# A change to a kernel

A Trainium2 kernel in raw Bass. Each change is traced through the code before it is run; then its result is given, and at the end why.

## The inputs

From the reference program:

~~~python
D_MODEL = 1024
BATCH = 1
SEQ = 1024
DEPTH = 1
DEC_BATCH = 8
DEC_SEQ = 4
PAST_LEN = 1024
PAGE_SIZE = 128
A_HEADS = 8
A_HEAD_DIM = 64
A_ROT_DIM = A_HEAD_DIM // 4
A_PATTERNS = ((128, 1), (512, 4), (2048, 16))
A_MAX_WINDOW = 2048
A_WIDTH = A_HEADS * A_HEAD_DIM
B_HEADS = 8
B_NOPE_DIM = 64
B_ROPE_DIM = 32
B_V_DIM = 64
B_Q_LORA = 384
B_KV_LORA = 256
D_FF = 4 * D_MODEL
PLE_DIM = 256
ROPE_THETA = 500000.0
RMS_EPS = 1e-6
Q_BLOCK = 128
IN_SPLITS = (A_WIDTH, A_WIDTH, A_WIDTH, B_Q_LORA, B_KV_LORA, B_ROPE_DIM, D_MODEL, D_MODEL)
D_IN = sum(IN_SPLITS)
kernel_name = 'hybrid_dilated_mla_decoder_step'
_drawn_inputs = setup_inputs
def setup_inputs(seed: int = 0) -> dict:
    key = jax.random.key(seed)
    ks = jax.random.split(key, 26)
    n_pages = PAST_LEN // PAGE_SIZE
    n_used = DEC_BATCH * n_pages
    n_phys = (5 * n_used + 3) // 4
    wb = min(A_MAX_WINDOW, PAST_LEN)
    f32 = jnp.float32
    def nrm(k, shape, scale=1.0):
        return jax.random.normal(k, shape, f32) * scale
    def gain(k, shape):
        return 1.0 + 0.05 * jax.random.normal(k, shape, f32)
    page_table = jax.random.permutation(ks[6], n_phys)[:n_used].reshape(DEC_BATCH, n_pages).astype(jnp.int32)
    return {
        'x_prompt': nrm(ks[0], (BATCH, SEQ, D_MODEL)),
        'x_sample': nrm(ks[1], (DEC_BATCH, DEC_SEQ, D_MODEL)),
        'cache_win_k': nrm(ks[2], (DEPTH, DEC_BATCH, wb, A_HEADS, A_HEAD_DIM)),
        'cache_win_v': nrm(ks[3], (DEPTH, DEC_BATCH, wb, A_HEADS, A_HEAD_DIM)),
        'cache_ckv': nrm(ks[4], (DEPTH, n_phys, PAGE_SIZE, B_KV_LORA)),
        'cache_kpe': nrm(ks[5], (DEPTH, n_phys, PAGE_SIZE, B_ROPE_DIM)),
        'page_table': page_table,
        'p_prompt': nrm(ks[7], (DEPTH, BATCH, SEQ, PLE_DIM)),
        'p_sample': nrm(ks[8], (DEPTH, DEC_BATCH, DEC_SEQ, PLE_DIM)),
        'g_mix': gain(ks[9], (DEPTH, D_MODEL)),
        'w_in': nrm(ks[10], (DEPTH, D_MODEL, D_IN), D_MODEL ** -0.5),
        'g_q': gain(ks[11], (DEPTH, B_Q_LORA)),
        'w_uq': nrm(ks[12], (DEPTH, B_Q_LORA, B_HEADS * (B_NOPE_DIM + B_ROPE_DIM)), B_Q_LORA ** -0.5),
        'g_kv': gain(ks[13], (DEPTH, B_KV_LORA)),
        'w_uk': nrm(ks[14], (DEPTH, B_KV_LORA, B_HEADS, B_NOPE_DIM), B_KV_LORA ** -0.5),
        'w_uv': nrm(ks[15], (DEPTH, B_KV_LORA, B_HEADS, B_V_DIM), B_KV_LORA ** -0.5),
        'w_oa': nrm(ks[16], (DEPTH, A_WIDTH, D_MODEL), A_WIDTH ** -0.5),
        'w_ob': nrm(ks[17], (DEPTH, B_HEADS * B_V_DIM, D_MODEL), (B_HEADS * B_V_DIM) ** -0.5),
        'w_o': nrm(ks[18], (DEPTH, D_MODEL, D_MODEL), D_MODEL ** -0.5),
        'g_ffn': gain(ks[19], (DEPTH, D_MODEL)),
        'w_up': nrm(ks[20], (DEPTH, D_MODEL, D_FF), D_MODEL ** -0.5),
        'w_down': nrm(ks[21], (DEPTH, D_FF, D_MODEL), D_FF ** -0.5),
        'g_ple': gain(ks[22], (DEPTH, D_MODEL)),
        'w_ple_gate': nrm(ks[23], (DEPTH, D_MODEL, D_MODEL), D_MODEL ** -0.5),
        'w_ple': nrm(ks[24], (DEPTH, PLE_DIM, D_MODEL), PLE_DIM ** -0.5),
        'g_final': gain(ks[25], (D_MODEL,)),
    }
def setup_inputs(seed=0):
    import zlib
    import numpy as np
    out = dict(_drawn_inputs(seed))
    spreads = {}
    factors = {'cache_kpe': 3.624, 'g_q': 8.0, 'g_ple': 22.136}
    for name, (base, spread) in spreads.items():
        noise = np.random.default_rng([zlib.crc32(name.encode()), seed]).standard_normal(out[name].shape)
        drawn = base * np.exp(spread * noise) if base else spread * noise
        out[name] = __import__('jax').numpy.asarray(drawn.astype(out[name].dtype))
    for name, factor in factors.items():
        out[name] = (out[name] * factor).astype(out[name].dtype)
    return out
~~~

## The kernel

This version passes the check below. Parts that the changes do not touch are left out, as marked.

~~~python
from contextlib import ExitStack
import numpy as np
import concourse.bass as bass
from concourse import mybir
F32 = mybir.dt.float32
F32R = mybir.dt.float32r
I32 = mybir.dt.int32
ALU = mybir.AluOpType
ACT = mybir.ActivationFunctionType
P = 128
D = 1024
SEQ = 1024
NSEQ, TDEC = 8, 4
NS = NSEQ * TDEC
T = SEQ + NS
NT = SEQ // P + 1
ROWS = [P] * (NT - 1) + [NS]
NCH = 3
CH = T // NCH
KD = D // P
H = 8
E = 64
# ... lines 23 to 38 left out
BYTES = 4
BASE = 16512
R1 = BASE + 7168
R2 = R1 + 2 * KD * T * BYTES
# ... lines 43 to 47 left out
class Room:
    def __init__(self, nc, start, end=TOP):
        self.nc, self.next, self.end = nc, start, end
    def __call__(self, name, shape, dt=F32):
        size = -(-int(np.prod(shape[1:])) * BYTES // 32) * 32
        assert self.next + size <= self.end, (name, self.next + size, self.end)
        made = self.nc.alloc_sbuf_tensor_at(name, list(shape), dt, offset=self.next)
        self.next += size
        return made
# ... lines 57 to 62 left out
        self.cache_win_v = io["cache_win_v"]
# ... lines 64 to 90 left out
        self.mask_w_c = io["mask_w_c"]
# ... lines 92 to 101 left out
        self.win_v_sample = io["win_v_sample"]
        self.ckv_sample = io["ckv_sample"]
        self.kpe_sample = io["kpe_sample"]
def build(nc, io):
    with ExitStack() as ctx:
        g = Program(nc, io)
        g.stage_sems = []
        def sem(name):
            g.stage_sems.append(nc.alloc_semaphore(name=name))
            return g.stage_sems[-1]
        g.sem = sem
        g.bank = ctx.enter_context(nc.psum_tensor("bank", [P, 8, 512], F32))
# ... lines 114 to 119 left out
        g.v_d = dram("v_d", (T, H * E))
        room = Room(nc, BASE, R1)
        g.ident = room("ident", [P, P])
# ... lines 123 to 125 left out
        g.rstd_bc = room("rstd_bc", [P, T])
# ... lines 127 to 135 left out
        room = Room(nc, R1, R2)
        g.h_hi = room("h_hi", [P, KD, T], F32R)
        g.h_lo = room("h_lo", [P, KD, T], F32R)
        room = Room(nc, R_CQ)
# ... lines 140 to 142 left out
        room = Room(nc, R2)
        g.qb_t = room("qb_t", [BH, H, T])
        g.kb_t = room("kb_t", [BH, H, SEQ])
        g.vb = room("vb", [P, NT - 1, H * E])
        g.room_kept = room.next
        g.w_uv_sb = room("w_uv_sb", [P, 2, H * E])
        g.ckv_t = room("ckv_t", [P, 2, T])
        g.kpe_t = room("kpe_t", [RD, NS])
        g.ql_t = room("ql_t", [P, 2, NSEQ, H, TDEC])
        g.qpe_t = room("qpe_t", [RD, NSEQ, H, TDEC])
        g.room_b = room.next
        room = Room(nc, g.room_b, R_CQ)
        g.w_uq_sb = room("w_uq_sb", [P, 3, H * BH])
        g.w_uk_sb = room("w_uk_sb", [P, 2, H * E])
        g.cos_b_sb = room("cos_b_sb", [P, NT, 16])
        g.sin_b_sb = room("sin_b_sb", [P, NT, 16])
        g.g_q_sb = room("g_q_sb", [P, 3])
        g.l_in = g.sem("l_in")
        project_natural(g)
        project_gates(g)
        room = Room(nc, R1, R2)
        g.o_hi = room("o_hi", [P, KD, T], F32R)
        g.o_lo = room("o_lo", [P, KD, T], F32R)
        g.latent_mask = Room(nc, Ahead.start_of("latent") - SEQ * BYTES)("latent_mask", [P, NT - 1, P])
        project_latents(g)
        renew_semaphores(g)
        g.win_nat = Room(nc, g.room_b)("win_nat", [P, 3, NT - 1, H * E // 2])
        g.wqk_in = [g.sem(f"wqk_in{m}") for m in range(4)]
        g.wt_full = g.sem("wt_full")
# ... lines 172 to 181 stand in the diff
        nc.clear_and_free_semaphores(g.stage_sems)
def renew_semaphores(g):
    g.nc.clear_and_free_semaphores(g.stage_sems)
    g.stage_sems.clear()
    g.nc.all_engine_barrier()
def inverse_root(pool, g, out, total, scale, scaled, at, done):
    pool.tensor_scalar(out, total, scale, EPS, ALU.mult, ALU.add).then_inc(scaled, 1)
    pool.wait_ge(scaled, at)
    half = g.nhalf[:out.shape[0], :].to_broadcast(list(out.shape))
    pool.tensor_tensor(out, out, half, ALU.pow).then_inc(done, 1)
def project_natural(g):
    nc = g.nc
    room = Room(nc, R2, R_CQ)
    g.gate_stage_at = room.next
    w_st = room("wn_st", [P, KD, 512])
    g.gate_split_at = room.next + KD * 512 * BYTES
    w_hi = room("wn_hi", [P, 2, KD, 512], F32R)
    w_lo = room("wn_lo", [P, 2, KD, 512], F32R)
    early = Room(nc, room.next)
    nat = early("nat", [P, 3, 512])
    room_after_nat = early.next
    x_nat = room("x_nat", [P, 3, D])
# ... lines 204 to 215 left out
    square = Room(nc, g.ckv_at)("square", [P, D])
    room = Room(nc, room_after_nat, x_nat_end)
# ... lines 218 to 224 left out
    squared, scaled, rooted, normed, turned, l_step, lat_out, lat_tabs, l_set = map(g.sem, (
        "l_squared", "l_scaled", "l_rooted", "l_normed", "l_turned", "l_step", "l_out", "l_tabs", "l_set"))
    (consts, x_squared, tr, t_copied, hg_ready, hi_done, lo_done, stat_ready, rstd_ready, diag_ready, bc_full,
     bc_got, gain_in, gain_t, set_up, got_gain, p_full, p_got, rstd8_set) = map(g.sem, (
         "consts", "x_squared", "tr", "t_copied", "hg_ready", "hi_done", "lo_done", "stat_ready", "rstd_ready",
         "diag_ready", "bc_full", "bc_got", "gain_in", "gain_t", "set_up", "got_gain", "p_full", "p_got", "rstd8_set"))
    x_in = [g.sem(f"x_in{j}") for j in range(3)]
    x_out = [g.sem(f"x_out{j}") for j in range(2)]
    p_in = [g.sem(f"p_in{j}") for j in range(2)]
    p_out = [g.sem(f"p_out{j}") for j in range(2)]
    wn_in, wn_hi, wn_lo, n_full, n_got, roped, tabs, ra_s = map(
        g.sem, ("wn_in", "wn_hi", "wn_lo", "n_full", "n_got", "roped", "tabs", "ra_s"))
    nat_out = [g.sem(f"nat_out{j}") for j in range(3)]
# ... lines 238 to 241 left out
    steps = [(b, t) for b in range(5) for t in range(NT)]
# ... lines 243 to 245 left out
    def low_block(eng, b):
        n = BLK_COLS[b][1]
        eng.tensor_tensor(w_lo[:, b % 2, :, :n], w_st[:, :, :n], w_hi[:, b % 2, :, :n].bitcast(F32),
                          ALU.subtract).then_inc(wn_lo, 1)
    with nc.Block() as block:
        @block.sync
        def _(sp):
            def load_x(t):
# ... lines 254 to 256 left out
                src = g.x_prompt[0, t * P:(t + 1) * P, :] if t < NT - 1 else g.x_sample.rearrange("n t d -> (n t) d")
                sp.dma_start(x_nat[:ROWS[t], t % 3, :], src).then_inc(x_in[t % 3], 16)
            def load_p(t):
                if t >= 2:
                    sp.wait_ge(p_full, t - 1)
                src = g.p_prompt[0, 0, t * P:(t + 1) * P, :] if t < NT - 1 else g.p_sample[0].rearrange("s t c -> (s t) c")
                sp.dma_start(p_nat[:ROWS[t], t % 2, :], src).then_inc(p_in[t % 2], 16)
# ... lines 264 to 269 left out
            sp.dma_start(g.ident[:, :], g.ident_c).then_inc(consts, 16)
# ... lines 271 to 276 left out
            for tab, src in ((cos_a, g.cos_a_c), (sin_a, g.sin_a_c)):
                sp.dma_start(tab[:, :, :], src).then_inc(tabs, 16)
# ... lines 279 to 290 left out
            for tab, src in ((cos_b, g.cos_b_c), (sin_b, g.sin_b_c)):
                sp.dma_start(tab[:, :, :], src).then_inc(lat_tabs, 16)
# ... lines 293 to 318 left out
        def _(pool):
            for n in range(2 * NT):
# ... lines 321 to 323 left out
                pool.tensor_tensor(g.h_lo[where], hg[:, n % 2, :, :ROWS[t]], g.h_hi[where].bitcast(F32),
                                   ALU.subtract).then_inc(lo_done, 1)
# ... lines 326 to 340 left out
        def _(pe):
            def turn_x(t):
                pe.wait_ge(x_in[t % 3], 16 * (t // 3 + 1))
                for half in range(2):
# ... lines 345 to 347 left out
                    for k in range(4):
                        at = (4 * half + k) * P
# ... lines 350 to 398 left out
        def _(act):
# ... lines 400 to 439 left out
            for t in range(NT):
# ... lines 441 to 443 left out
                act.activation(square[:ROWS[t], :], x_nat[:ROWS[t], t % 3, :], ACT.Square,
                               accum_out=stat[:ROWS[t], t:t + 1]).then_inc(x_squared, 1)
# ... lines 446 to 454 left out
            for s in range(NT - 4, 5 * NT):
# ... lines 456 to 463 left out
                if 2 * NT <= s < 3 * NT:
                    t = s - 2 * NT
                    for which, (x, w) in enumerate(((g.cq, QL), (g.ckv, KL))):
                        if t or which:
                            act.wait_ge(squared, 2 * t + which)
                        act.activation(lat_square[:ROWS[t], :w], x[:ROWS[t], t, :w], ACT.Square,
                                       accum_out=lat_stat[:ROWS[t], which, t:t + 1]).then_inc(squared, 1)
# ... lines 471 to 473 left out
        def _(dve):
# ... lines 475 to 499 left out
            for t in range(NT):
# ... lines 501 to 504 left out
                if t % 3 == 2:
                    dve.wait_ge(bc_full, t + 1)
                    at, w = (t - 2) * P, 2 * P + r
# ... lines 508 to 530 left out
def copy_cache(eng, g, cache, out, s, n):
    eng.dma_start(out[0, bass.ds(s, n), 0:PAST, :, :].rearrange("n s h e -> n s (h e)"),
                  cache[0, bass.ds(s, n)].rearrange("n s h e -> n s (h e)")).then_inc(g.copied, 16)
# ... lines 534 to 555 left out
        last = pe.matmul(out, v, a, start=False, stop=n == len(ks) - 1)
# ... lines 557 to 572 left out
def project_gates(g):
    nc = g.nc
    room = Room(nc, g.gate_split_at + KD * 512 * BYTES, g.room_kept)
# ... lines 576 to 583 left out
    with nc.Block() as block:
        @block.sync
        def _(sp):
            def pair(i):
# ... lines 588 to 596 left out
        def _(pool):
            def pair(i):
# ... lines 599 to 605 left out
        def _(pe):
            def pair(i):
# ... lines 608 to 615 left out
        def _(dve):
            def pair(i):
# ... lines 618 to 626 left out
        def _(act):
            def pair(i):
# ... lines 629 to 650 left out
def project_latents(g):
    nc = g.nc
    room = Room(nc, R1, R2)
# ... lines 654 to 665 left out
    with nc.Block() as block:
        @block.sync
        def _(sp):
            sp.wait_ge(cq_full, NT)
            sp.wait_ge(ck_full, NT)
            sp.dma_start(g.latent_mask[:, :, :], g.mask_b_c).then_inc(mask_in, 16)
            sp.wait_ge(mask_in, 16)
        @block.tensor
        def _(pe):
            def turn_latents(t):
# ... lines 676 to 686 left out
                pe.transpose(g.bank[:w, 7, 2 * P:2 * P + r], g.ckv[:r, t, c0:], g.ident[:r, :r]).then_inc(ck_full, 1)
# ... lines 688 to 747 left out
            for c in range(2):
                for h in range(H):
                    at = (c * H + h) * NS
# ... lines 751 to 753 left out
        def _(act):
            def turned_out(t):
                r = ROWS[t]
                for half in range(2):
                    act.wait_ge(qt, 2 * t + half + 1)
                    act.activation(g.qb_t[:, 4 * half:4 * half + 4, t * P:t * P + r],
                                   g.bank[:BH, 4 + half, :].rearrange("p (h c) -> p h c", h=4)[:, :, :r], ACT.Copy).then_inc(qtg, 1)
            act.wait_ge(rq_done, 1)
            for t in range(NT):
                r = ROWS[t]
                for half in range(2):
# ... lines 765 to 768 left out
                    act.activation(q_nat[:r, t % 2, half * QL:(half + 1) * QL], g.bank[:r, n % 4, :QL], ACT.Copy,
                                   scale=root_q[:r, t:t + 1]).then_inc(qg, 1)
# ... lines 771 to 773 left out
            for j in range(NT - 1):
                act.wait_ge(vf, j + 1)
                act.activation(g.vb[:, j, :], g.bank[:, j % 4, :], ACT.Copy).then_inc(vg, 1)
        @block.vector
        def _(dve):
            def take_latents(t):
                r = ROWS[t]
                toks = slice(t * P, t * P + r)
                dve.wait_ge(cq_full, t + 1)
                dve.tensor_tensor(cq_t[:, :, toks], g.bank[:, 6, :3 * P].rearrange("p (k c) -> p k c", k=3)[:, :, :r],
                                  g_q[:, :].unsqueeze(2).to_broadcast([P, 3, r]), ALU.mult).then_inc(cq_got, 1)
                dve.wait_ge(ck_full, t + 1)
                b = g.bank[:, 7, :].rearrange("p (k c) -> p k c", k=4)
                if t < NT - 1:
                    dve.tensor_copy(g.kb_t[E:BH, :, toks], b[E:BH, 2:3, :].to_broadcast([RD, H, P]))
                else:
                    dve.tensor_copy(g.kpe_t[:, :], b[:RD, 2, :r])
                dve.tensor_copy(g.ckv_t[:, :, toks], b[:, 0:2, :r]).then_inc(ck_got, 1)
            dve.tensor_scalar(root_q[:, :], g.root[:, 0, :], BH ** -0.5, None, ALU.mult).then_inc(rq_done, 1)
            dve.wait_ge(l_in, 6 * 16)
            take_latents(0)
            for t in range(NT):
                if t + 1 < NT:
                    take_latents(t + 1)
                r = ROWS[t]
                dve.wait_ge(qg, 2 * t + 2)
                rotate(dve, q_nat[:r, t % 2, :].rearrange("p (h e) -> p h e", e=BH)[:, :, E:], 16, cos_b[:r, t, :],
                       sin_b[:r, t, :], ra[:r], rb[:r], H, l_step, 2 * t, qr, t)
            for n in range(4):
                dve.wait_ge(uk_full, n + 1)
                dve.tensor_copy(w_ukt[:, 2 * n:2 * n + 2, :, :].rearrange("e h c p -> e (h c p)"), g.bank[:E, 6 + n % 2, :]).then_inc(uk_got, 1)
            for n in range(2 * H):
                h, half = divmod(n, 2)
                dve.wait_ge(kf, n + 1)
                dve.tensor_copy(g.kb_t[:E, h, half * 512:(half + 1) * 512], g.bank[:E, 6 + n % 2, :]).then_inc(kg, 1)
            dve.wait_ge(lf, 1)
            dve.tensor_copy(g.qpe_t[:, :, :, :].rearrange("r s h t -> r h s t"),
                            g.bank[:RD, 4, :H * NS].rearrange("r (h s t) -> r h s t", h=H, s=NSEQ))
            dve.wait_ge(lf, 2)
# ... lines 813 to 974 stand in the diff
def far_columns(i):
    return max(0, i - 1) * MW
def attend_window(g, ahead):
    nc = g.nc
    room = Room(nc, R2, ahead.start)
    sem = lambda name: g.sem(f"w_{name}")
    q_c = room("qw_c", [P, H // 2, SEQ])
    k_c = room("kw_c", [P, H // 2, RES, SEQ // RES])
    v_near = room("vw_near", [P, NT - 1, H * E])
    v_far = room("vw_far", [P, RES, 2, H * E])
    mask_nat = room("window_mask_nat", [P, NT - 1, P])
    mask = room("window_mask", [P, FAR + 2 * P])
    prob = room("window_prob", [P, 2, 3, FAR + 2 * P])
    prob_t = room("window_prob_t", [P, 2, 2, 4, P])
    top = room("window_top", [P, 2, 3, 4])
    assert room.next <= g.room_b
    (mask_in, mask_set, v_in, s_full, s_got, e_done, inv_done, p_ready, t_full, t_got, o_full, o_hi_s, o_got) = map(sem, (
        "mask_in", "mask_set", "v_in", "s_full", "s_got", "e_done", "inv_done", "p_ready", "t_full", "t_got", "o_full",
        "o_hi", "o_got"))
    steps = [(pair, i) for pair in range(H // 2) for i in reversed(range(NT - 1))]
    N = len(steps)
    def width(i):
# ... lines 997 to 1000 left out
    with nc.Block() as block:
        @block.sync
        def _(sp):
            for r in range(RES):
                src = g.mask_w_c.rearrange("(m r) b k -> r m b k", r=RES)[r]
                sp.dma_start(mask_nat[r * MW:(r + 1) * MW, :, :], src).then_inc(mask_in, 16)
            load_queries_and_keys(g, sp, (3,))
            for r in range(RES):
                src = g.v_d[:SEQ, :].rearrange("(j m r) c -> r m j c", m=MW, r=RES)[r]
                sp.dma_start(v_near[r * MW:(r + 1) * MW, :, :], src).then_inc(v_in, 16)
            for k in range(2):
                src = g.v_d[k * 512:(k + 1) * 512, :].rearrange("(p r) c -> p r c", r=RES)
                sp.dma_start(v_far[:, :, k, :], src).then_inc(v_in, 16)
            sp.wait_ge(g.wt_full, 16)
            ahead.load(g, sp)
        @block.tensor
        def _(pe):
            def scores(s):
                pair, i = steps[s]
                f = far_columns(i)
                if s >= 2:
                    pe.wait_ge(s_got, 2 * s - 2)
                for r in range(RES if f else 0):
                    for side in range(2):
                        lo = E * side
                        pe.matmul(g.bank[r * MW:(r + 1) * MW, 2 * (s % 2) + side, :f], q_c[lo:lo + E, pair, i * P + r * MW:i * P + (r + 1) * MW],
                                  k_c[lo:lo + E, pair, r, :f], start=True, stop=True)
                for j in range(max(0, i - 1), i + 1):
                    at = f + (j - max(0, i - 1)) * P
                    for side in range(2):
                        lo = E * side
                        last = pe.matmul(g.bank[:, 2 * (s % 2) + side, at:at + P], q_c[lo:lo + E, pair, i * P:(i + 1) * P],
                                         k_c[lo:lo + E, pair, :, j * MW:(j + 1) * MW], start=True, stop=True)
                last.then_inc(s_full, 1)
            def transposes(s):
                pair, i = steps[s]
                for side in range(2):
                    pe.wait_ge(p_ready, 2 * s + side + 1)
                    if s >= 1:
                        pe.wait_ge(t_got, 2 * s - 1 + side)
                    for n, (what, at) in enumerate(turned(i)):
                        last = pe.transpose(g.bank[:, 4 + side, n * P:(n + 1) * P], prob[:, side, s % 3, at:at + P], g.ident[:, :])
                    last.then_inc(t_full, 1)
            def values(s):
                pair, i = steps[s]
                f = far_columns(i)
                if s == 0:
                    pe.wait_ge(v_in, 96)
                if s >= 8 and s % 4 == 0:
                    pe.wait_ge(o_got, s // 4 - 1)
                pe.wait_ge(t_got, 2 * s + 2)
                at = (i % 4) * P
                blocks = turned(i)
                for n, (what, c) in enumerate(blocks):
                    if what != "far":
                        j = i - 1 if what == "prev" else i
                        for side in range(2):
                            lo, h = E * side, 2 * pair + side
# ... lines 1059 to 1062 left out
                    for r in range(RES):
                        for side in range(2):
                            lo, h = E * side, 2 * pair + side
                            last = pe.matmul(g.bank[lo:lo + E, 6 + s // 4 % 2, at + r * MW:at + (r + 1) * MW],
                                             v_far[:rows, r, c // P, h * E:(h + 1) * E],
                                             prob_t[:rows, s % 2, side, n, r * MW:(r + 1) * MW],
                                             start=False, stop=n == len(blocks) - 1 and r == RES - 1)
                last.then_inc(o_full, 1)
            turn_window(pe, g)
            for odd in range(2):
                pe.wait_ge(g.wt_got[odd], 8)
            scores(0)
            scores(1)
            for s in range(N):
                if s + 2 < N:
                    scores(s + 2)
# ... lines 1079 to 1081 left out
            values(N - 1)
        @block.vector
        def _(dve):
            def largest(s, side):
                w = width(steps[s][1])
                dve.wait_ge(s_full, s + 1)
                if s >= 3:
                    dve.wait_ge(t_full, 2 * (s - 3) + side + 1)
                dve.tensor_tensor_reduce(out=prob[:, side, s % 3, :w], in0=g.bank[:, 2 * (s % 2) + side, :w],
                                         in1=mask[:, FAR + 2 * P - w:], scale=-1.0, scalar=-FLOOR, op0=ALU.add, op1=ALU.min,
                                         accum_out=top[:, side, s % 3, 0:1]).then_inc(s_got, 1)
            def divide(s, side):
                w = width(steps[s][1])
                dve.wait_ge(e_done, 2 * s + side + 1)
                dve.reciprocal(top[:, side, s % 3, 3:4], top[:, side, s % 3, 2:3]).then_inc(inv_done, 1)
                dve.wait_ge(inv_done, 2 * s + side + 1)
                dve.tensor_scalar(prob[:, side, s % 3, :w], prob[:, side, s % 3, :w], top[:, side, s % 3, 3:4], None,
                                  ALU.mult).then_inc(p_ready, 1)
            def take(n):
                pair, i = steps[4 * n + 3]
                place = lambda x: x[:, pair, i * P:(i + 4) * P].rearrange("p (a m r) -> p a r m", a=4, r=RES)
                src = g.bank[:, 6 + n % 2, :].rearrange("p (a r m) -> p a r m", a=4, r=RES)
                dve.wait_ge(o_full, 4 * n + 4)
                dve.tensor_copy(place(g.o_hi), src).then_inc(o_hi_s, 1)
                dve.wait_ge(o_hi_s, n + 1)
                dve.tensor_tensor(place(g.o_lo), src, place(g.o_hi).bitcast(F32), ALU.subtract).then_inc(o_got, 1)
            dve.wait_ge(mask_in, 64)
            for r in range(RES):
                rows = slice(r * MW, (r + 1) * MW)
                dve.tensor_copy(mask[rows, :FAR].rearrange("p (b m) -> p b m", m=MW),
                                mask_nat[rows, :NT - 3, :].rearrange("p b (m r) -> p b m r", r=RES)[:, :, :, r])
            dve.tensor_copy(mask[:, FAR:].rearrange("p (b r m) -> p b r m", b=2, r=RES),
                            mask_nat[:, NT - 3:, :].rearrange("p b (m r) -> p b r m", r=RES)).then_inc(mask_set, 1)
            take_window(g, 1, dve.tensor_copy, dve, q_c, k_c)
            dve.wait_ge(mask_set, 1)
            for s in range(2):
                for side in range(2):
                    largest(s, side)
# ... lines 1120 to 1127 stand in the diff
        @block.scalar
        def _(act):
            def exponent(s, side):
                w = width(steps[s][1])
                act.wait_ge(s_got, 2 * s + side + 1)
                act.activation(prob[:, side, s % 3, :w], prob[:, side, s % 3, :w], ACT.Exp, scale=-1.0,
                               bias=top[:, side, s % 3, 0:1], accum_out=top[:, side, s % 3, 2:3]).then_inc(e_done, 1)
            take_window(g, 0, lambda out, src: act.activation(out, src, ACT.Copy), act, q_c, k_c)
            for s in range(2):
                for side in range(2):
                    exponent(s, side)
            for s in range(N):
                if s >= 2:
                    act.wait_ge(o_full, s - 1)
                for side in range(2):
                    act.wait_ge(t_full, 2 * s + side + 1)
                    n = len(turned(steps[s][1]))
                    act.activation(prob_t[:, s % 2, side, :n, :].rearrange("p a b -> p (a b)"),
                                   g.bank[:, 4 + side, :n * P], ACT.Copy).then_inc(t_got, 1)
                    if s + 2 < N:
                        exponent(s + 2, side)
def load_queries_and_keys(g, sp, jobs):
    for m in jobs:
        x, half = divmod(m, 2)
        if m >= 3:
            sp.wait_ge(g.wt_full, 4 * (m - 2))
        src = (g.q_d, g.k_d)[x][:SEQ, half * 256:(half + 1) * 256]
        sp.dma_start(g.win_nat[:, m % 3], src.rearrange("(t p) c -> p t c", p=P)).then_inc(g.wqk_in[m], 16)
def turn_window(pe, g):
    for n in range(16):
        m, tile, quad = n // 4, n // 2 % 2, n % 2
        pe.wait_ge(g.wqk_in[m], 16)
        if n >= 4:
            pe.wait_ge(g.wt_got[n % 2], n // 2 - 1)
        for t in range(4):
            last = pe.transpose(g.bank[:, 4 + n % 4, t * P:(t + 1) * P],
                                g.win_nat[:, m % 3, 4 * quad + t, tile * P:(tile + 1) * P], g.ident[:, :])
        last.then_inc(g.wt_full, 1)
def take_window(g, odd, copy, eng, q_t, k_t):
    for n in range(odd, 16, 2):
        m, tile, quad = n // 4, n // 2 % 2, n % 2
        x, half = divmod(m, 2)
        eng.wait_ge(g.wt_full, n + 1)
        src = g.bank[:, 4 + n % 4, :]
        if x == 0:
            copy(q_t[:, 2 * half + tile, quad * 512:(quad + 1) * 512].rearrange("p (a r m) -> p a r m", a=4, r=RES),
                 src.rearrange("p (a m r) -> p a r m", a=4, r=RES)).then_inc(g.wt_got[odd], 1)
        else:
            copy(k_t[:, 2 * half + tile, :, quad * P:(quad + 1) * P], src.rearrange("p (c r) -> p r c", r=RES)).then_inc(g.wt_got[odd], 1)
class Ahead:
# ... lines 1178 to 1181 left out
    def __init__(self, g, kind):
        self.kind, self.start = kind, self.start_of(kind)
        room = Room(g.nc, self.start)
        if kind == "window":
            self.keys, self.vals = (room(f"ws_{n}0", [P, SK, H * E]) for n in ("keys", "vals"))
            self.k_in, self.v_in = ([g.sem(f"ws_{n}_in{j}") for j in range(3)] for n in "kv")
        else:
            self.keys = self.vals = room("ls_keys0", [P, NPAGE, KL + RD])
            self.pages = room("ls_pages", [1, NSEQ * NPAGE], I32)
            self.k_in, self.v_in = ([g.sem(f"ls_{n}_in{j}") for j in range(4)] for n in ("ckv", "kpe"))
            self.pages_in = g.sem("pages_in")
# ... lines 1193 to 1200 left out
    def load_rotary(self, g, pool):
        pool.wait_ge(self.pages_in, 16)
        load_pages(pool, self.pages, 0, g.cache_kpe, self.keys[:, :, KL:], self.v_in[0])
# ... lines 1204 to 1212 left out
def attend_sample(g, kind, ahead):
    nc = g.nc
    window = kind == "window"
# ... lines 1216 to 1219 left out
    room = Room(nc, R2, RW if window else g.room_kept)
    sem = lambda name: g.sem(f"{tag}_{name}")
    if window:
# ... lines 1223 to 1231 left out
        v_new_in = [sem(f"v_new_in{j}") for j in range(3)]
# ... lines 1233 to 1239 left out
    mask = room(f"{tag}_mask", [NS, width])
    masked = room(f"{tag}_masked", [NS, width])
    prob = room(f"{tag}_prob", [NS, width])
    prob_t = room(f"{tag}_prob_t", [P, tiles + 1, NS])
    top = room(f"{tag}_top", [NS, 2, 4])
    o_nat = room(f"{tag}_o_nat", [NS, vcols])
    (c_in, new_full, new_got, q_set, k_full, s_full, s_got, e_done, inv_done, p_ready,
     pt_full, pt_got, o_full, o_taken, ot_full, ot_got, o_hi_s) = map(sem, (
         "c_in", "new_full", "new_got", "q_set", "k_full", "s_full", "s_got", "e_done",
         "inv_done", "p_ready", "pt_full", "pt_got", "o_full", "o_taken", "ot_full", "ot_got", "o_hi"))
    k_got = [sem(f"k_got{odd}") for odd in range(2)]
    k_in, v_in = ahead.k_in, ahead.v_in
# ... lines 1252 to 1255 left out
    def take_keys(eng, s, odd):
        copy = eng.tensor_copy if odd else lambda out, src: eng.activation(out, src, ACT.Copy)
        if s >= 1:
            eng.wait_ge(s_full, s)
        for n in range(odd, tiles, 2):
# ... lines 1261 to 1266 left out
            last.then_inc(k_got[odd], 1)
    def exponent(act, s):
        act.wait_ge(s_got, s + 1)
        if s >= 1:
            act.wait_ge(pt_full, s)
        act.activation(prob[:, :], masked[:, :], ACT.Exp, scale=-1.0, bias=top[:, s % 2, 0:1], accum_out=top[:, s % 2, 2:3]).then_inc(e_done, 1)
    scores_flat = g.bank[:NS, 0:3, :].rearrange("p a b -> p (a b)")[:, :width]
    with nc.Block() as block:
        @block.sync
        def _(sp):
# ... lines 1277 to 1303 left out
        def _(pool):
# ... lines 1305 to 1315 left out
        def _(pe):
# ... lines 1317 to 1329 left out
            def scores(s):
                for odd in range(2):
                    pe.wait_ge(k_got[odd], (s + 1) * each[odd])
                pe.wait_ge(new_got, s + 1)
                if s >= 1:
                    pe.wait_ge(s_got, s)
                for at in range(0, width, 512):
                    w = min(512, width - at)
                    out = g.bank[:NS, at // 512, :w]
                    if window:
                        for k in range(4):
                            last = pe.matmul(out, q_rows[:, k, s].rearrange("p h t -> p (h t)"), key_t[:, k, at:at + w],
                                             start=k == 0, stop=k == 3)
                    else:
                        for k in range(2):
                            pe.matmul(out, g.ql_t[:, k, s].rearrange("p h t -> p (h t)"), key_t[:, k, at:at + w],
                                      start=k == 0, stop=False)
                        last = pe.matmul(out, g.qpe_t[:, s].rearrange("p h t -> p (h t)"), pe_t[:, at:at + w],
                                         start=False, stop=True)
                last.then_inc(s_full, 1)
# ... lines 1350 to 1378 left out
            if window:
                pe.wait_ge(c_in, n_const)
                for x in (q_new, k_new):
                    for k in range(4):
                        at = (0 if x is q_new else P) + k * NS
# ... lines 1384 to 1401 left out
            if not window:
                pe.wait_ge(ot_got, NSEQ)
                for h in range(H):
                    lo = E * (h % 2)
# ... lines 1406 to 1410 left out
        def _(act):
# ... lines 1412 to 1421 left out
        def _(dve):
# ... lines 1423 to 1430 left out
            if window:
# ... lines 1432 to 1435 left out
                for h in range(H):
                    lo, k = E * (h % 2), h // 2
# ... lines 1438 to 1444 left out
            def largest(s):
                dve.wait_ge(s_full, s + 1)
                if s >= 1:
                    dve.wait_ge(e_done, s)
                dve.tensor_tensor_reduce(out=masked[:, :], in0=scores_flat, in1=mask[:, :], scale=-1.0, scalar=-FLOOR,
                                         op0=ALU.add, op1=ALU.min, accum_out=top[:, s % 2, 0:1]).then_inc(s_got, 1)
            def divide(s):
                dve.wait_ge(e_done, s + 1)
                dve.reciprocal(top[:, s % 2, 3:4], top[:, s % 2, 2:3]).then_inc(inv_done, 1)
                dve.wait_ge(inv_done, s + 1)
                dve.tensor_scalar(prob[:, :], prob[:, :], top[:, s % 2, 3:4], None, ALU.mult).then_inc(p_ready, 1)
# ... lines 1456 to 1461 left out
            def take_result(s):
                dve.wait_ge(ot_full, s + 1)
                if window:
                    at = SEQ + s * TDEC
                    for odd in range(2):
                        lo = E * odd
                        src = g.bank[lo:lo + E, 7, 0:160].rearrange("p (a c) -> p a c", c=NS + 2 * TDEC)[:, :, odd * TDEC:(odd + 1) * TDEC]
                        place = (slice(lo, lo + E), slice(0, H // 2), slice(at, at + TDEC))
# ... lines 1470 to 1497 left out
            if not window:
                dve.wait_ge(ot_full, NSEQ + 1)
                for odd in range(2):
                    lo = E * odd
                    src = g.bank[lo:lo + E, 5 + odd, :P].rearrange("p (a c) -> p a c", a=4)
                    place = (slice(lo, lo + E), slice(H // 2, H), slice(SEQ, T))
# ... lines 1504 to 1507 left out
    def __init__(self, g, kind, w, act, out=None, gain=None, per_unit=3):
        self.kind, self.w, self.act, self.out, self.gain, self.per_unit = kind, w, act, out, gain, per_unit
# ... lines 1510 to 1517 left out
def run_tail(g):
    nc = g.nc
    room = Room(nc, RM)
    g.hg, g.tmp = room("f_hg", [P, 2, CH]), room("f_tmp", [P, 2, CH])
    g.gate_in_sb = room("f_gates", [P, 2, 2, CH])
    room = Room(nc, R1, R2)
    h = (room("h2_hi", [P, KD, T], F32R), room("h2_lo", [P, KD, T], F32R))
    room = Room(nc, R2, RW)
    z = (room("z_hi", [P, KD, T], F32R), room("z_lo", [P, KD, T], F32R))
    room = Room(nc, R2, RW)
    a = (room("a_hi", [P, KD, T], F32R), room("a_lo", [P, KD, T], F32R))
    room = Room(nc, R2, RW)
# ... lines 1530 to 1548 left out
    g.steps = []
# ... lines 1550 to 1557 left out
    steps = g.steps
    with nc.Block() as block:
        @block.sync
        def _(sp):
            sp.dma_start(g.x[:, :, :], g.xt_d).then_inc(g.x_in, 16)
            for st in steps:
                def pair(i, st=st):
# ... lines 1565 to 1585 left out
        def _(pool):
            for st in steps:
                def pair(i, st=st):
# ... lines 1589 to 1613 left out
        def _(pe):
            for st in steps:
# ... lines 1616 to 1619 left out
                def pair(i, st=st):
# ... lines 1621 to 1634 left out
        def _(dve):
# ... lines 1636 to 1657 left out
        def _(act):
            for q in range(2):
                load_gates(act, g, 0, q)
            for st in steps:
# ... lines 1662 to 1666 left out
                def pair(i, st=st, last=False):
# ... lines 1668 to 1698 left out
        out, src = g.y[:r, t % 3, :], g.bank[:r, 2 * (t % 3):2 * (t % 3) + 2, :].rearrange("p a b -> p (a b)")
# ... lines 1700 to 1726 left out
    src = g.gate_d.rearrange("a k p t -> k p a t")[bass.ds(i * 2 + q // 3, 1), :, :, c * CH:(c + 1) * CH]
# ... lines 1728 to 1823 left out
        last = pe.matmul(g.bank[:ROWS[t], 7, t:t + 1], total[:, t * P:t * P + ROWS[t]], g.ones[:, 0:1], start=True, stop=True)
# ... lines 1825 to 1837 left out
    for b, (bank, a, z) in enumerate(((6, 0, 512), (7, 512, 1024), (6, 1024, T))):
# ... lines 1839 to 1899 left out
~~~

## The check

Each version is built for the chip and then run in the instruction-level simulator with its race detector on. The run must end, and the outputs must be finite and agree with the reference within bounds. A version can fail by a data race, a semaphore race, a deadlock, NaN or inf, wrong values, a read of memory that it has not written, or a refusal by the build. The simulator fills memory that was never written with NaN and refuses most reads of bytes that still belong to an earlier tile. The race detector takes semaphore waits and drains, with what follows from them, as order. Queue order serves between TensorE's matmuls and transposes, except in the row-tile case below; on another engine it does not order a compute instruction's write after an earlier compute instruction's read, whatever the distance. It also counts as data races, when nothing orders them, two engines on one PSUM bank and 32-partition quadrant, reads included; two matmuls from different row tiles of one tiling mode into one bank and quadrant; and two Pool instructions in which different Q7 cores both read or both write the same 16 partitions, the cores being counted from each operand's start partition. A wait on an engine's compute instruction covers its earlier compute instructions. Most reads of SBUF or PSUM bytes last written under another tensor's name are refused, padding included.

## Change 1, to the kernel above

~~~diff
--- before.py
+++ after.py
@@ -172,10 +172,7 @@
         g.wt_got = [g.sem(f"wt_got{odd}") for odd in range(2)]
         for kind in ("latent", "window"):
             ahead = Ahead(g, kind)
-            if kind == "window":
-                attend_window(g, ahead)
-            else:
-                attend_prompt(g, kind, ahead)
+            (attend_window if kind == "window" else attend_latent)(g, ahead)
             attend_sample(g, kind, ahead)
         renew_semaphores(g)
         run_tail(g)
@@ -813,162 +810,140 @@
             for c in range(2):
                 dve.tensor_copy(g.ql_t[:, c].rearrange("p s h t -> p h s t"),
                                 g.bank[:, 5, c * H * NS:(c + 1) * H * NS].rearrange("p (h s t) -> p h s t", h=H, s=NSEQ))
-def attend_prompt(g, kind, ahead):
+def attend_latent(g, ahead):
     nc = g.nc
-    window = kind == "window"
-    room = Room(nc, R2, ahead.start) if window else Room(nc, g.room_b, ahead.start - SEQ * BYTES)
-    sem = lambda name: g.sem(f"{kind[0]}_{name}")
-    if window:
-        q_t = room("qw_t", [P, H // 2, SEQ])
-        k_t = room("kw_t", [P, H // 2, SEQ])
-        v = room("vw", [P, NT - 1, H * E])
-        head = lambda x, h: x[E * (h % 2):E * (h % 2) + E, h // 2, :]
-    else:
-        q_t, k_t, v = g.qb_t, g.kb_t, g.vb
-        head = lambda x, h: x[:, h, :]
-    mask = room(f"{kind}_mask", [P, NT - 1, P]) if window else g.latent_mask
-    prob = room(f"{kind}_prob", [P, 4, SEQ])
-    prob_t = room(f"{kind}_prob_t", [P, 2, NT - 1, P])
-    top = room(f"{kind}_top", [P, 4, 4])
-    mask_in, v_in, s_full, s_got, e_done, inv_done, p_ready, t_full, t_got, o_full, o_hi_s, o_got = map(sem, (
-        "mask_in", "v_in", "s_full", "s_got", "e_done", "inv_done", "p_ready", "t_full", "t_got", "o_full", "o_hi", "o_got"))
-    steps = [(h, i) for h in range(H) for i in reversed(range(NT - 1))]
+    room = Room(nc, g.room_b, ahead.start - SEQ * BYTES)
+    sem = lambda name: g.sem(f"l_{name}")
+    q_t, k_t, v, mask = g.qb_t, g.kb_t, g.vb, g.latent_mask
+    prob = room("latent_prob", [P, 2, 3, SEQ])
+    top = room("latent_top", [P, 2, 3, 4])
+    prob_t = Room(nc, R1, R1 + H // 2 * T * BYTES)("latent_prob_t", [P, 2, 2, NT - 1, P])
+    s_full, s_got, e_done, inv_done, p_ready, t_full, t_got, o_full, o_hi_s, o_got = map(sem, (
+        "s_full", "s_got", "e_done", "inv_done", "p_ready", "t_full", "t_got", "o_full", "o_hi", "o_got"))
+    steps = [(pair, i) for pair in range(H // 2) for i in reversed(range(NT - 1))]
     groups = []
     n = 0
-    for h, i in steps:
+    for pair, i in steps:
         mine = []
-        for j in range(0, i + 1, 4):
-            mine.append((n, j, min(j + 4, i + 1)))
-            n += 1
+        for side in range(2):
+            for j in range(0, i + 1, 4):
+                mine.append((n, side, j, min(j + 4, i + 1)))
+                n += 1
         groups.append(mine)
     N = len(steps)
     with nc.Block() as block:
         @block.sync
         def _(sp):
-            if window:
-                sp.dma_start(mask[:, :, :], g.mask_w_c).then_inc(mask_in, 16)
-                load_queries_and_keys(g, sp, (3,))
-                sp.dma_start(v[:, :, :], g.v_d[:SEQ, :].rearrange("(t p) c -> p t c", p=P)).then_inc(v_in, 16)
-                sp.wait_ge(g.wt_full, 16)
             ahead.load(g, sp)
-            if not window:
-                for s in range(NSEQ):
-                    sp.wait_ge(o_got, s * (N // NSEQ) + 1)
-                    copy_cache(sp, g, g.cache_win_v, g.win_v_sample, s, 1)
+            for s in range(NSEQ):
+                sp.wait_ge(o_got, s * (N // NSEQ) + 1)
+                copy_cache(sp, g, g.cache_win_v, g.win_v_sample, s, 1)
         @block.gpsimd
         def _(pool):
-            if not window:
-                ahead.load_rotary(g, pool)
+            ahead.load_rotary(g, pool)
         @block.tensor
         def _(pe):
             def scores(s):
-                h, i = steps[s]
-                if s >= 2:
-                    pe.wait_ge(s_got, s - 1)
-                for at in range(0, (i + 1) * P, 512):
-                    w = min(512, (i + 1) * P - at)
-                    last = pe.matmul(g.bank[:, 2 * (s % 2) + at // 512, :w], head(q_t, h)[:, i * P:(i + 1) * P],
-                                     head(k_t, h)[:, at:at + w], start=True, stop=True)
-                last.then_inc(s_full, 1)
+                pair, i = steps[s]
+                for side in range(2):
+                    h = 2 * pair + side
+                    if s >= 1:
+                        pe.wait_ge(s_got, 2 * s - 1 + side)
+                    for at in range(0, (i + 1) * P, 512):
+                        w = min(512, (i + 1) * P - at)
+                        last = pe.matmul(g.bank[:, 2 * side + at // 512, :w], q_t[:, h, i * P:(i + 1) * P],
+                                         k_t[:, h, at:at + w], start=True, stop=True)
+                    last.then_inc(s_full, 1)
             def transposes(s):
-                pe.wait_ge(p_ready, s + 1)
-                for n, a, b in groups[s]:
-                    if n >= 2:
-                        pe.wait_ge(t_got, n - 1)
+                for n, side, a, b in groups[s]:
+                    pe.wait_ge(p_ready, 2 * s + side + 1)
+                    if n >= 3:
+                        pe.wait_ge(t_got, n - 2)
                     for j in range(a, b):
-                        last = pe.transpose(g.bank[:, 4 + n % 2, (j - a) * P:(j - a + 1) * P],
-                                            prob[:, s % 4, j * P:(j + 1) * P], g.ident[:, :])
+                        last = pe.transpose(g.bank[:, 4 + n % 3, (j - a) * P:(j - a + 1) * P],
+                                            prob[:, side, s % 3, j * P:(j + 1) * P], g.ident[:, :])
                     last.then_inc(t_full, 1)
             def values(s):
-                h, i = steps[s]
-                if window and s == 0:
-                    pe.wait_ge(v_in, 16)
-                if s >= 2:
-                    pe.wait_ge(o_got, s - 1)
-                lo = E * (h % 2)
-                for n, a, b in groups[s]:
-                    pe.wait_ge(t_got, n + 1)
-                    for j in range(a, b):
-                        last = pe.matmul(g.bank[lo:lo + E, 6 + s % 2, :P], v[:, j, h * E:(h + 1) * E],
-                                         prob_t[:, s % 2, j, :], start=j == 0, stop=j == i)
+                pair, i = steps[s]
+                if s >= 4:
+                    pe.wait_ge(o_got, s - 3)
+                pe.wait_ge(t_got, groups[s][-1][0] + 1)
+                at = s % 4 * P
+                for j in range(i + 1):
+                    for side in range(2):
+                        lo, h = E * side, 2 * pair + side
+                        last = pe.matmul(g.bank[lo:lo + E, 7, at:at + P], v[:, j, h * E:(h + 1) * E],
+                                         prob_t[:, s % 2, side, j, :], start=j == 0, stop=j == i)
                 last.then_inc(o_full, 1)
-            if window:
-                turn_window(pe, g)
-                for odd in range(2):
-                    pe.wait_ge(g.wt_got[odd], 8)
-            for s in range(3):
-                scores(s)
+            scores(0)
             for s in range(N):
-                if s + 3 < N:
-                    scores(s + 3)
+                if s + 1 < N:
+                    scores(s + 1)
                 transposes(s)
                 if s >= 1:
                     values(s - 1)
             values(N - 1)
         @block.vector
         def _(dve):
-            def largest(s):
-                h, i = steps[s]
+            def largest(s, side):
+                pair, i = steps[s]
                 w = (i + 1) * P
-                dve.wait_ge(s_full, s + 1)
-                if s >= 4:
-                    dve.wait_ge(t_full, groups[s - 4][-1][0] + 1)
-                dve.tensor_tensor_reduce(out=prob[:, s % 4, :w],
-                                         in0=g.bank[:, 2 * (s % 2):2 * (s % 2) + 2, :].rearrange("p a b -> p (a b)")[:, :w],
+                dve.wait_ge(s_full, 2 * s + side + 1)
+                if s >= 3:
+                    dve.wait_ge(t_full, groups[s - 3][-1][0] + 1)
+                dve.tensor_tensor_reduce(out=prob[:, side, s % 3, :w],
+                                         in0=g.bank[:, 2 * side:2 * side + 2, :].rearrange("p a b -> p (a b)")[:, :w],
                                          in1=mask[:, NT - 2 - i:, :].rearrange("p a b -> p (a b)"),
                                          scale=-1.0, scalar=-FLOOR, op0=ALU.add, op1=ALU.min,
-                                         accum_out=top[:, s % 4, 0:1]).then_inc(s_got, 1)
-            def divide(s):
-                h, i = steps[s]
+                                         accum_out=top[:, side, s % 3, 0:1]).then_inc(s_got, 1)
+            def divide(s, side):
+                pair, i = steps[s]
                 w = (i + 1) * P
-                dve.wait_ge(e_done, s + 1)
-                dve.reciprocal(top[:, s % 4, 3:4], top[:, s % 4, 2:3]).then_inc(inv_done, 1)
-                dve.wait_ge(inv_done, s + 1)
-                dve.tensor_scalar(prob[:, s % 4, :w], prob[:, s % 4, :w], top[:, s % 4, 3:4], None, ALU.mult).then_inc(p_ready, 1)
+                dve.wait_ge(e_done, 2 * s + side + 1)
+                dve.reciprocal(top[:, side, s % 3, 3:4], top[:, side, s % 3, 2:3]).then_inc(inv_done, 1)
+                dve.wait_ge(inv_done, 2 * s + side + 1)
+                dve.tensor_scalar(prob[:, side, s % 3, :w], prob[:, side, s % 3, :w], top[:, side, s % 3, 3:4], None,
+                                  ALU.mult).then_inc(p_ready, 1)
             def take(s):
-                h, i = steps[s]
-                lo = E * (h % 2)
-                tile = h // 2 + (0 if window else H // 2)
-                place = (slice(lo, lo + E), tile, slice(i * P, (i + 1) * P))
+                pair, i = steps[s]
+                place = (slice(None), H // 2 + pair, slice(i * P, (i + 1) * P))
+                src = g.bank[:, 7, s % 4 * P:(s % 4 + 1) * P]
                 dve.wait_ge(o_full, s + 1)
-                dve.tensor_copy(g.o_hi[place], g.bank[lo:lo + E, 6 + s % 2, :P]).then_inc(o_hi_s, 1)
+                dve.tensor_copy(g.o_hi[place], src).then_inc(o_hi_s, 1)
                 dve.wait_ge(o_hi_s, s + 1)
-                dve.tensor_tensor(g.o_lo[place], g.bank[lo:lo + E, 6 + s % 2, :P], g.o_hi[place].bitcast(F32),
-                                  ALU.subtract).then_inc(o_got, 1)
-            if window:
-                take_window(g, 1, dve.tensor_copy, dve, q_t, k_t)
-                dve.wait_ge(mask_in, 16)
-            largest(0)
-            largest(1)
+                dve.tensor_tensor(g.o_lo[place], src, g.o_hi[place].bitcast(F32), ALU.subtract).then_inc(o_got, 1)
+            largest(0, 0)
+            largest(0, 1)
             for s in range(N):
-                divide(s)
-                if s + 2 < N:
-                    largest(s + 2)
+                for side in range(2):
+                    divide(s, side)
+                    if s + 1 < N:
+                        largest(s + 1, side)
                 if s >= 2:
                     take(s - 2)
             take(N - 2)
             take(N - 1)
         @block.scalar
         def _(act):
-            def exponent(s):
-                h, i = steps[s]
+            def exponent(s, side):
+                pair, i = steps[s]
                 w = (i + 1) * P
-                act.wait_ge(s_got, s + 1)
-                act.activation(prob[:, s % 4, :w], prob[:, s % 4, :w], ACT.Exp, scale=-1.0, bias=top[:, s % 4, 0:1],
-                               accum_out=top[:, s % 4, 2:3]).then_inc(e_done, 1)
-            if window:
-                take_window(g, 0, lambda out, src: act.activation(out, src, ACT.Copy), act, q_t, k_t)
-            exponent(0)
-            exponent(1)
+                act.wait_ge(s_got, 2 * s + side + 1)
+                act.activation(prob[:, side, s % 3, :w], prob[:, side, s % 3, :w], ACT.Exp, scale=-1.0,
+                               bias=top[:, side, s % 3, 0:1], accum_out=top[:, side, s % 3, 2:3]).then_inc(e_done, 1)
+            exponent(0, 0)
+            exponent(0, 1)
             for s in range(N):
                 if s >= 2:
                     act.wait_ge(o_full, s - 1)
-                for n, a, b in groups[s]:
+                for n, side, a, b in groups[s]:
+                    if side == 1 and a == 0 and s + 1 < N:
+                        exponent(s + 1, 0)
                     act.wait_ge(t_full, n + 1)
-                    act.activation(prob_t[:, s % 2, a:b, :].rearrange("p a b -> p (a b)"),
-                                   g.bank[:, 4 + n % 2, :(b - a) * P], ACT.Copy).then_inc(t_got, 1)
-                if s + 2 < N:
-                    exponent(s + 2)
+                    act.activation(prob_t[:, s % 2, side, a:b, :].rearrange("p a b -> p (a b)"),
+                                   g.bank[:, 4 + n % 3, :(b - a) * P], ACT.Copy).then_inc(t_got, 1)
+                if s + 1 < N:
+                    exponent(s + 1, 1)
 RES = 4
 MW = P // RES
 FAR = (NT - 3) * MW
@@ -1120,8 +1095,8 @@
             for s in range(N):
                 for side in range(2):
                     divide(s, side)
-                    if s + 2 < N:
-                        largest(s + 2, side)
+                for side in range(2 if s + 2 < N else 0):
+                    largest(s + 2, side)
                 if s >= 5 and s % 4 == 1:
                     take((s - 5) // 4)
             take(N // 4 - 1)
~~~

### Trace

1. Hunks.
- `build`: "latent" now calls `attend_latent`; "window" still calls `attend_window`.
- `attend_latent` replaces `attend_prompt`. Steps become (pair, i), N = 4 × 8 = 32, two sides per step. `prob` [P,2,3,SEQ], `top` [P,2,3,4]. `prob_t` [P,2,2,8,P] moves to `Room(nc, R1, R1 + H // 2 * T * BYTES)`. Semaphore prefix stays `l_`; `mask_in` and `v_in` go.
- TensorE: scores into banks `2 * side + at // 512`; transposes into `4 + n % 3` (banks 4, 5, 6); values into bank 7 at columns `s % 4 * P`, guarded by `o_got >= s - 3`.
- VectorE: `largest` and `divide` per side; `take` reads `g.bank[:, 7, s % 4 * P:...]`.
- ScalarE: `exponent` per side, copies from `4 + n % 3`.
- `attend_window`, VectorE loop: both `divide` calls now precede both `largest(s + 2, side)`.

2. Space. `prob_t` needs 2·2·8·128·4 = 16384 bytes; the room is 4·1056·4 = 16896 bytes, so the assert holds. It overlays tiles 0 to 3 of `o_hi`, while the latent `take` writes tile `H // 2 + pair` (4 to 7, from byte 16896). Every `prob_t` block read by `values` (j = 0..i, both sides) is written under that name by the ScalarE copy of step s. The window `take` later writes `o_hi` tiles 0 to 3 before anything reads them. The other room grows from 16384 + 8192 + 64 = 24640 bytes to 24576 + 96 = 24672, which is 32 bytes; its end comes from lines left out.

3. Score banks. Side 0 uses banks 0–1, side 1 banks 2–3, on every step. `scores(s)` waits `s_got >= 2s - 1 + side`. `s_got` counts `largest` in order (0,0), (0,1), (1,0), so `largest(s-1, side)` is increment 2(s-1)+side+1 = 2s-1+side. The counts match: s=1 waits 1 and 2, s=31 waits 61 and 62. `largest` waits `s_full >= 2s + side + 1`, one increment per side. Bank reuse is ordered.

4. Transpose banks. Steps with i ≥ 4 have four groups, others two. Step 0: n = 0..3, banks 4, 5, 6, 4. Group n waits `t_got >= n - 2`, the copy of group n-3, which last read the same bank; n=3 waits 1. The copy waits `t_full >= n + 1`. Meanwhile groups n+1 and n+2 sit in the other two banks.

5. `prob`, `top`, `prob_t` slots. `largest(s)` overwrites slot `s % 3` after `t_full >= groups[s-3][-1][0] + 1`, the last transpose of step s-3, which follows `p_ready`, `divide` and `exponent` of that step. `exponent` writes `top[..., 2:3]` after `s_got`, which follows from the same chain. The copy into `prob_t[:, s % 2]` waits `o_full >= s - 1`, that is `values(s-2)`. `values(s)` waits for the last group of step s. These close.

6. Can the queues deadlock? TensorE: scores(0), scores(1), transposes(0), scores(2), transposes(1), values(0), scores(3), transposes(2), values(1). VectorE: largest(0,0), largest(0,1), divide(0,0), largest(1,0), divide(0,1), largest(1,1). ScalarE: exponent(0,0), exponent(0,1), copies 0 and 1, exponent(1,0), copies 2 and 3, exponent(1,1). `scores(s+1)` needs `largest(s, ·)`, issued in VectorE trip s-1 after `divide(s-1, ·)`, which needs `exponent(s-1, ·)` from ScalarE trip s-2, which needs transposes(s-2), already issued. `take(s-2)` in VectorE trip s needs values(s-2) from TensorE trip s-1, whose needs lie in VectorE trip s-1. ScalarE's `o_full >= s - 1` is met in TensorE trip s-1. No cycle. `e_done` order (s+1,0), (s+1,1) matches the waits in `divide`. The sync waits `s * 4 + 1` end at 29 ≤ 32.

7. Written-bits in bank 7. `start=j == 0` is issued per side, side 0 on partitions 0–63 and side 1 on 64–127. These are different quadrants, so the two groups keep their bits. A `start` clears bits, not data, so earlier column blocks keep their values. Both sides use full 128-row operands, the same row tile.

8. Does a VectorE read of bank 7 meet a TensorE write of bank 7? All steps now share that bank, on all four quadrants. `take(0)` waits `o_full >= 1` and reads `g.bank[:, 7, 0:128]` twice. `values(1)` writes `g.bank[:, 7, 128:256]`. Its explicit waits: none on `o_got`, since `s >= 4` is false, and `t_got` for the last group of step 1 (n = 7, so 8). Does anything earlier on TensorE follow from `take(0)`? `take(0)` is issued at the end of VectorE trip 2, after `divide(2,1)` and `largest(3,1)`. Before `values(1)` TensorE has waited in scores(3) for `s_got >= 6` (`largest(2,1)`, trip 1) and in transposes(2) for `p_ready >= 6` (`divide(2,1)`, trip 2, before `take(0)`). The `t_got` waits reach ScalarE copies of step 2, which follow at most `exponent(3,0)` and so `largest(3,0)`, also before `take(0)`. So `values(1)` is not ordered after `take(0)`.

9. The other direction: is `take(0)` ordered after `values(1)`? It waits only `o_full >= 1`. The VectorE waits before it are `s_full >= 8` (scores(3), issued before values(1)), `t_full` of step 0, and `e_done >= 6` (`exponent(2,1)`, ScalarE trip 1, which has no wait on `values(1)`; ScalarE waits `o_full >= 2` only in trip 3). Nothing orders the pair either way.

10. Middle trip: `values(10)` waits `o_got >= 7`, that is `take(6)`, which protects the same columns only. `take(9)` lies at the end of VectorE trip 11, while TensorE runs values(10) in trip 11 after `divide(11,1)`. The same overlap recurs on each step up to `take(30)` against values(31). The columns are disjoint, but the Trainium skill's page "PSUM — Partial Sum Buffer" states that two engines on one bank and quadrant collide even at different addresses, and that guarding must go by bank and quadrant. The check counts this as a data race. The old code alternated banks `6 + s % 2` and waited `o_got >= s - 1`, which kept reader and writer apart.

11. `attend_window` reorder. `s_got` and `p_ready` orders are unchanged. `largest(s+2, side)` needs scores(s+2), issued in TensorE trip s after `s_got >= 2s + 2` from VectorE trip s-2, and `t_full` of step s-1. The TensorE lines for transposes in that loop are left out. `divide(s,1)` needs `exponent(s,1)` from ScalarE trip s-2, which needs nothing from VectorE trip s. The printed lines show no cycle.

12. Weighing. Space, slot reuse, counts and queue order close. The one fault is the unordered pair on bank 7, first `values(1)` against `take(0)`, missing from the wait graph on every schedule and met early in the latent stage. The forecast is a PSUM bank conflict reported as a data race.

Verdict before the run: it fails with a data race (chance of passing: 4 in 100).

### Result

The version failed with a data race.

~~~text
PsumBankConflict: PSUM bank conflict (core 0): PE WRITE(bank) and the earlier DVE READ(bank) both use PSUM bank 7, partitions 0-31, and nothing orders them: the earlier instruction is DVE instruction #417 and engine PE is only synchronized with DVE instructions through #414.
Prior Instruction I-4887 : DVE TensorCopy wait:S[l_o_full]>=1 out=[dt.float32r@o_hi_2910_set+5120:[[8448, 128], [1, 128]]] in=[dt.float32@bank_set+3584:[[4096, 128], [1, 128]]]  update:S[l_o_hi]++1
Current Instruction I-3962 :  PE Matmult wait:S[l_t_got]>=8 out=[dt.float32@bank_set+3712:[[4096, 64], [1, 128]]] in=[dt.float32@latent_prob_t_3608_set+2048:[[4096, 128], [1, 128]], dt.float32@vb_64_set:[[4096, 128], [1, 64]]] start_tensor_calc=True stop_tensor_calc=False tile_size=(128, 64) tile_position=(0, 0) 
~~~

## Trying a fix

Step 8 found it: DVE #417, `take(0)`, reads PSUM bank 7 while PE's `values(1)`, waiting only `l_t_got` >= 8, writes columns 128–255; PE knows DVE only through #414. Since every step shares that bank, each `values(s)` must wait for `take(s - 1)`, namely `o_got >= s`.

~~~diff
--- before.py
+++ after.py
@@ -866,6 +866,6 @@
             def values(s):
                 pair, i = steps[s]
-                if s >= 4:
-                    pe.wait_ge(o_got, s - 3)
+                if s >= 1:
+                    pe.wait_ge(o_got, s)
                 pe.wait_ge(t_got, groups[s][-1][0] + 1)
                 at = s % 4 * P
~~~

Each `take` now precedes the next `values`, and `o_full` orders the other direction. The new wait cannot close a cycle: `take(s - 1)` in VectorE trip s + 1 needs `scores(s + 2)`, `exponent(s + 1, 1)` and `values(s - 1)`, all obtainable before `values(s)` in TensorE trip s + 1; `take(N - 2)` follows `values(N - 2)`. Counts run 1 to 31 and space is unchanged. The residual risk is a fault this conflict hid in the window reorder or the `prob_t` overlay. Chance of passing: 88 in 100.

The patched version passed the check.

The run confirms that `o_got >= s` orders bank 7 and closes no cycle; the patched version was not run on a chip. The patch cures the fault with the order that a single shared bank needs. It gives up the overlap of `values(s)` with `take(s - 1)`, so the column rotation `s % 4 * P` no longer lets a write run beside a read. The window reorder passed only together with the rest.

## Why change 1 failed

The deciding rule comes from the Trainium skill's page "PSUM — Partial Sum Buffer": two engines on one bank and quadrant collide even at different columns, so a guard on the same column block is not enough. Before the change, the alternating banks `6 + s % 2` with `o_got >= s - 1` kept `values` away from the bank being read.

By that page a chip is harmed when the accesses overlap: status 1004 and mostly wrong reads (not run).

The trace in hindsight. The forecast before the first run was right. Steps 8 and 9 decided it, and step 10 gave the rule; these three hold. Step 2 covered only the prompt columns of `o_hi` tiles 0 to 3; the sample columns are written in left-out lines, as is the end of the room that grows by 32 bytes. Step 11 rested on left-out TensorE lines. The patched version keeps the `prob_t` overlay, that room, the window reorder and step 4's three-bank rotation, and it ran to the end, so the check accepts all four together.

To carry over. When a change packs successive matmul outputs into column blocks of one PSUM bank, check that each write is ordered against every VectorE or ScalarE access, read or write, to that bank and quadrant, not only against an access to the same columns.
